# Two-layer hybrid block: differential attention, gated recurrence, convolutional gated feed-forward network

A Trainium2 kernel in raw Bass, and a series of changes to it. Each change is traced through the code, then its result is given.

The kernel keeps the activations transposed in SBUF and runs two layers, streaming the weights unit by unit from HBM into the two slots of `raw`. ScalarE rounds each unit into `wH`, GpSimd writes the remainder into `wL`, and TensorE multiplies with three products per block in `triple`. The first 40 slots of a layer interleave the projections with the recurrence levels, the attention steps and the norms, and the feed-forward part runs mostly in hardware loops. VectorE evicts units, applies the rotary embedding and updates `x`, while the sync queue loads weights and swaps half-heads into `swp`. Every order between engines is a counted semaphore, most with a per-layer base in `Signal.at`, and `Chain` orders VectorE against itself.

## The inputs

The reference program's inputs, by name, type and shape:

~~~text
x: float32 [1, 512, 1024]
positions: int32 [1, 512]
mix_norm_g: float32 [2, 1024]
w_in: float32 [2, 1024, 4096]
q_norm_g: float32 [2, 64]
k_norm_g: float32 [2, 64]
lam_q1: float32 [2, 64]
lam_k1: float32 [2, 64]
lam_q2: float32 [2, 64]
lam_k2: float32 [2, 64]
diff_out_g: float32 [2, 128]
hg_lb_logits: float32 [2, 2, 512]
hg_out_g: float32 [2, 128]
w_out: float32 [2, 1024, 1024]
ffn_norm_g: float32 [2, 1024]
w_up: float32 [2, 1024, 5632]
conv_w: float32 [2, 3, 5632]
conv_b: float32 [2, 5632]
w_down: float32 [2, 2816, 1024]
~~~

## The kernel

This version passes the check below. Parts that the changes do not touch are left out, as marked.

~~~python
from contextlib import ExitStack
import numpy as np
import concourse.bass as bass
from concourse import mybir
F32 = mybir.dt.float32
F32R = mybir.dt.float32r
I32 = mybir.dt.int32
U8 = mybir.dt.uint8
ALU = mybir.AluOpType
ACT = mybir.ActivationFunctionType
AX = mybir.AxisListType
P = 128
D = 1024
S = 512
DEPTH = 2
HEADS = 4
HD = 64
DFF = 2816
EPS = 1e-6
KT = D // P
TT = S // P
FT = DFF // P
UNIT = KT * P
N_IN, N_OUT, N_UP, N_DOWN = 32, 8, 2 * FT, FT
U_OUT = N_IN
U_UP = U_OUT + N_OUT
U_DOWN = U_UP + N_UP
UNITS = U_DOWN + N_DOWN
ROWS = FT - 4
U_TAIL = U_DOWN + ROWS
PARTS = {"dq": 0, "dk": 1, "dv": 2, "hq": 3, "zf": 4, "zb": 5, "hi": 6, "hg": 7}
ORDER = [("zf", 0), ("zf", 1), ("zb", 0), ("zb", 1), ("hq", 0), ("hq", 1),
# ... lines 33 to 36 left out
SLOTS = N_IN + N_OUT
AT = {unit: u for u, unit in enumerate(ORDER)}
GATES = [unit for unit in ORDER if unit[0] in ("zf", "zb")]
ROPES = [unit for unit in ORDER if unit[0] in ("dk", "dq")]
LEVELS = 11
ITEMS = 2 * (LEVELS + 1)
STEPS = 16
FIRST_ITEM, FIRST_STEP = 7, 17
STATS = {13: ("dk", 0), 14: ("dq", 0), 18: ("dk", 1), 19: ("dq", 1), 20: ("hgo", 0), 21: ("dk", 2), 22: ("dq", 2),
         23: ("hgo", 1), 24: ("dao", 0), 25: ("dk", 3), 26: ("dq", 3), 27: ("dao", 1), 30: ("dao", 2),
         31: ("hgo", 2), 32: ("hgo", 3), 34: ("dao", 3)}
JOB = {job: j for j, job in enumerate(STATS.values())}
OUT_HEADS = [("dao", 0), ("dao", 1), ("dao", 2), ("hgo", 0), ("hgo", 1), ("hgo", 2), ("hgo", 3), ("dao", 3)]
FINISH = {31: (0, 1), 32: (2, 3), 33: (4, 5), 34: (6, 7)}
LATE = 34
def item_of(s):
    n = s - FIRST_ITEM
    return n if 0 <= n < ITEMS else None
def step_of(s):
    a = s - FIRST_STEP
    return a if 0 <= a < STEPS else None
def tokens_of(s):
    return ORDER[s - 1] if 0 < s <= N_IN and ORDER[s - 1][0] in ("hi", "dv") else None
# ... lines 60 to 72 left out
X_BANK = [2, 3, 0, 1, 4, 5, 7, 6]
LEAD_HIGH = 6
C_IDENT = 0
C_MEAN_D = C_IDENT + P
C_MEAN_H = C_MEAN_D + P
C_FREQ = C_MEAN_H + P
C_LAM = C_FREQ + 1
C_OML = C_LAM + DEPTH
C_EPS = C_OML + DEPTH
C_LN8 = C_EPS + 1
NC = C_LN8 + 1
R_MIXG, R_FFNG, R_QG, R_KG, R_DAG, R_HGG = 0, 8, 16, 17, 18, 19
R_LAM = 20
R_QS, R_KS = 24, 25
R_CONV = 26
NR = R_CONV + 8 * (FT + 2)
class Signal:
    def __init__(self, sem, per):
        self.sem, self.per = sem, per
    def at(self, layer, n, step=None):
        at = layer * self.per + n
        return self.sem, at if step is None else step + at
class Chain:
    def __init__(self, eng, sem, base=0):
        self.eng, self.sem, self.base, self.n = eng, sem, base, 0
    def __call__(self, ins):
        ins.then_inc(self.sem, 1)
        self.n += 1
        self.eng.wait_ge(self.sem, self.base + self.n)
def build(nc, xT, wts, cst, msk, par, lbl, pos, outT):
# ... lines 103 to 106 left out
    def sb(name, shape, dt=F32, scope=ctx):
        return scope.enter_context(nc.sbuf_tensor(name, shape, dt))
    def sem(name):
        return ctx.enter_context(nc.semaphore(name))
    def signal(name, per):
        return Signal(sem(name), per)
    with ctx:
        M = sb("M", [P, 7 * P], U8)
# ... lines 115 to 123 left out
        hL = sb("hL", [P, KT, S], F32R)
        raw = sb("raw", [P, 2, UNIT])
        wH = sb("wH", [P, 2, UNIT], F32R)
        wL = sb("wL", [P, 2, UNIT], F32R)
        rms = sb("rms", [P, S])
        sq = sb("sq", [P, 2, S])
        rstd = sb("rstd", [P, 2, S])
        tmp = sb("tmp", [P, 2, S])
        cosT = sb("cosT", [P, S])
        sinT = sb("sinT", [P, S])
        C = sb("C", [P, NC])
        R = sb("R", [P, NR])
        sb("back", [P, 8])
        bank = [ctx.enter_context(nc.psum_tensor(f"bank{i}", [P, S], F32)) for i in range(8)]
        KK = sb("KK", [P, 2, HEADS * S], F32, mix)
        A = sb("A", [P, 2, TT, S], F32, mix)
        QQ = sb("QQ", [P, 2, HEADS * S], F32, mix)
        T = sb("T", [P, 2, HEADS * S], F32, mix)
        HI = sb("HI", [P, TT, S], F32, mix)
        V = sb("V", [P, TT, S], F32, mix)
        QO = sb("QO", [P, HEADS, S], F32, mix)
        K2 = sb("K2", [P, 2, S], F32, mix)
        E = sb("E", [P, 2, S], F32, mix)
        wT = sb("wT", [P, 2, TT, P], F32, mix)
        kx = sb("kx", [P, 2, S], F32, mix)
        swp = sb("swp", [P, 2, S], F32, mix)
        ev = sb("ev", [P, S], F32, mix)
        W = sb("W", [P, S], F32, mix)
# ... lines 152 to 180 left out
        hL_ready = signal("hL_ready", 16)
        unit_ev = signal("unit_ev", N_IN)
        z_sig = signal("z_sig", 8)
        z_done = signal("z_done", 8)
        bank6_full = signal("bank6_full", B6)
        bank6_free = signal("bank6_free", B6)
        swapped = [signal(f"swapped{c}", 4 * 64) for c in range(2)]
        squared = signal("squared", 16)
        rstd_ln = signal("rstd_ln", 16)
        rstd_ready = signal("rstd_ready", 16)
        scaled = signal("scaled", 16)
        hg_q = signal("hg_q", 20)
        hg_k = signal("hg_k", 16)
# ... lines 194 to 233 left out
        def cst_at(c, n=P):
            return C[:, c:c + n]
        def blocks(v, h):
            return v.rearrange("p (n two h) -> p n two h", two=2, h=h)
        def head(t, plane, hd, i=0, n=TT):
            return t[:, plane, hd * S + i * P:hd * S + (i + n) * P]
        def diag(r):
            return bass.AP(tensor=A[:].tensor, offset=r * TT * S, ap=[[2 * TT * S, P], [S + P, TT], [1, P]])
        def gs(hd):
            return T[:, hd // 2, (hd % 2) * S:(hd % 2 + 1) * S]
# ... lines 244 to 251 left out
        def unit_bank(u):
            return bank[4 if u == 0 else u % 2]
        def crossing(t, hd, i, h, left, n=1):
            side = HEADS * S * (1 if left == 0 else -1)
            return bass.AP(tensor=t[:].tensor, offset=left * HEADS * S + hd * S + i * P,
                           ap=[[2 * HEADS * S, P], [2 * h, n * P // (2 * h)], [side + h, 2], [1, h]])
        def rope_tile(kind, hd):
            return K2[:, hd % 2, :] if kind == "dk" else QO[:, hd, :]
        def out_head(kind, hd):
            return head(QQ, 0, hd) if kind == "hgo" else QO[:, hd, :]
        def input_high(act, k):
            act.activation(hH[:, k, :], x[:, k, :], ACT.Identity, scale=R[:, R_MIXG + k:R_MIXG + k + 1])\
               .then_inc(hH_ready.sem, 1)
        def low(dve, l, k, n, col):
            dve.wait_ge(*hH_ready.at(l, 8 * n + k + 1))
            dve.scalar_tensor_tensor(hL[:, k, :], x[:, k, :], R[:, col + k:col + k + 1], hH[:, k, :].bitcast(F32),
                                     ALU.mult, ALU.subtract).then_inc(hL_ready.sem, 1)
        def square_of(k):
            return rstd[:, 0, :] if k == 0 else (sq, tmp)[(k - 1) // 2 % 2][:, (k - 1) % 2, :]
        def add_square(eng, l, k, n):
            eng.wait_ge(*sq_ready.at(l, 8 * n + k + 1))
            if k + n > 1:
                eng.wait_ge(*sq_added.at(l, 7 * n + k - 1))
            eng.tensor_tensor(square_of(0), square_of(0), square_of(k), ALU.add).then_inc(sq_added.sem, 1)
        def load_params(sp_, row):
            sp_.dma_start(R[:], par[row].rearrange("a p n -> (a p) n")).then_inc(par_in.sem, 16)
        lraw, le, lp = sm[:, 0:2, :], sm[:, 2:4, :], sm[:, 4:6, :]
        lmax, lsum = sm[:, 6, :], sm[:, 7, :]
        with nc.Block() as block:
            @block.sync
            def _(sp_):
                load_params(sp_, slice(0, 1))
                for k in range(KT):
                    sp_.dma_start(x[:, k, :], xT[:, k, :]).then_inc(x_in[k], 16)
                sp_.dma_start(raw[:, 1, :], wts[1]).then_inc(raw_in[1].sem, 16)
                sp_.dma_start(posi, pos).then_inc(pos_in, 16)
                sp_.dma_start(M[:].bitcast(I32), msk).then_inc(masks_in, 16)
                def load(l, u):
                    sp_.wait_ge(*w_split.at(l, u - 1))
                    sp_.dma_start(raw[:, u % 2, :], wts[l * UNITS + u]).then_inc(raw_in[u % 2].sem, 16)
                def loads(l, first, end):
                    with sp_.Fori(first // 2, end // 2) as j:
                        for s in range(2):
                            sp_.wait_ge(*w_split.at(l, s - 1, j * 2))
                            row = wts[bass.ds(j * 2 + (l * UNITS + s), 1)].rearrange("a p n -> (a p) n")
                            sp_.dma_start(raw[:, s, :], row).then_inc(raw_in[s].sem, 16)
                def swap(l, n):
                    kind, hd = ROPES[n]
                    tile = K2 if kind == "dk" else QO
                    at = hd % 2 if kind == "dk" else hd
                    sp_.wait_ge(*unit_ev.at(l, AT[ROPES[n]] + 1))
                    if n >= 2:
                        sp_.wait_ge(*scaled.at(l, JOB[ROPES[n - 2]] + 1))
                    for p in range(0, P, HD // 2):
                        q = p ^ (HD // 2)
                        sp_.dma_start(swp[p:p + HD // 2, n % 2, :], tile[q:q + HD // 2, at, :]).then_inc(swapped[n % 2].sem, 16)
                for l in range(DEPTH):
                    for u in range(2, N_IN + 2):
                        load(l, u)
                        if u >= 3 and ORDER[u - 3] in ROPES:
                            swap(l, ROPES.index(ORDER[u - 3]))
                    loads(l, N_IN + 2, U_DOWN + 10)
                    if l + 1 < DEPTH:
                        sp_.wait_ge(dve_ffn, 3 * FT * (l + 1))
                        load_params(sp_, slice(l + 1, l + 2))
                    loads(l, U_DOWN + 10, UNITS + 2 if l + 1 < DEPTH else UNITS)
                for m_ in range(KT):
                    sp_.wait_ge(*x_upd.at(DEPTH - 1, KT + m_ + 1))
                    sp_.dma_start(outT[:, m_, :], x[:, m_, :]).then_inc(out_done, 16)
                sp_.wait_ge(out_done, 16 * KT)
            @block.gpsimd
            def _(pool):
                for l in range(DEPTH):
                    def split(u):
                        s = u % 2
                        pool.wait_ge(*w_high.at(l, u + 1))
                        for q in range(4):
                            at = slice(q * UNIT // 4, (q + 1) * UNIT // 4)
                            m = pool.tensor_tensor(wL[:, s, at], raw[:, s, at], wH[:, s, at].bitcast(F32), ALU.subtract)
                        m.then_inc(w_split.sem, 1)
                    def split_whole(u, s, step=None):
                        pool.wait_ge(*w_high.at(l, u + 1, step))
                        pool.tensor_tensor(wL[:, s, :], raw[:, s, :], wH[:, s, :].bitcast(F32), ALU.subtract)\
                            .then_inc(w_split.sem, 1)
                    def splits(first, end):
                        with pool.Fori(first // 2, end // 2) as j:
                            for s in range(2):
                                split_whole(s, s, j * 2)
                    def grow(pair, lv):
                        h = 2 ** (lv - 1)
                        tot = totals(pair, h)
                        pool.wait_ge(*lv_mm.at(l, 22 * pair + 2 * lv + 2))
                        pool.wait_ge(*hg_q.at(l, 10 * pair + lv + 1))
                        if pair + lv > 1:
                            pool.wait_ge(*hg_k.at(l, 8 * pair + lv - 1))
                        if lv == 2:
                            pool.wait_ge(*tot_ready.at(l, 7 * pair + 1))
                        if 1 < h < 128:
                            for d in range(2):
                                w = tot[:, d, :].rearrange("p (n two) -> p n two", two=2)
                                nxt = pool.tensor_tensor(totals(pair, 2 * h)[:, d, :], w[:, :, 0], w[:, :, 1], ALU.mult)
                            nxt.then_inc(tot_ready.sem, 1)
                        n = S // h
                        for half in range(2):
                            v = blocks(KK[:, half, pair * 2 * S:(pair + 1) * 2 * S], h)[:, :, half, :]
                            w = tot[:, half, :].rearrange("p (n two o) -> p n two o", two=2, o=1)[:, :, 1 - half, :]
                            last = pool.tensor_tensor(v, v, w.to_broadcast([P, n, h]), ALU.mult)
                        last.then_inc(hg_k.sem, 1)
                    if l == 0:
                        split_whole(0, 0)
                        split_whole(1, 1)
                    for s in range(SLOTS):
                        n = item_of(s)
                        if n is not None and 1 <= n % (LEVELS + 1) <= 8:
                            grow(*divmod(n, LEVELS + 1))
                        if s:
                            split(s + 1)
                        if s >= N_IN + 4:
                            for k in ((1, 2, 3), (4,), (5,), (6,))[s - N_IN - 4]:
                                add_square(pool, l, k, 1)
                    split_whole(U_UP + 1, 1)
                    add_square(pool, l, KT - 1, 1)
                    splits(U_UP + 2, U_TAIL + 2)
                    for j in range(4):
                        u = U_TAIL + 2 + j
                        if u < UNITS or l + 1 < DEPTH:
                            split_whole(u, u % 2)
                        if l + 1 < DEPTH:
                            for k in range(max(1, 2 * j), 2 * j + 2):
                                add_square(pool, l + 1, k, 0)
            @block.tensor
            def _(pe):
                for l in range(DEPTH):
                    def triple(out, s, a, rhs_h, rhs_l, first, last):
                        pe.matmul(out, wH[:, s, a:a + P], rhs_h, start=first, stop=False)
                        pe.matmul(out, wL[:, s, a:a + P], rhs_h, start=False, stop=False)
                        return pe.matmul(out, wH[:, s, a:a + P], rhs_l, start=False, stop=last)
                    def mean(n):
                        pe.wait_ge(*sq_added.at(l, 7 * n + 7))
                        pe.matmul(bank[5][:], cst_at(C_MEAN_D), square_of(0), start=True, stop=True).then_inc(sq_mean.sem, 1)
                    def lambdas():
                        pe.wait_ge(*lam_set.at(l, 1))
                        pe.matmul(bank[3][:, 0:2], cst_at(C_MEAN_D), lamc[:, 0:2], start=True, stop=True)\
                          .then_inc(lam_sum.sem, 1)
                    def column(u, out, ks, fresh=None):
                        for k in ks:
                            if fresh is not None:
                                pe.wait_ge(*hL_ready.at(l, 8 * fresh + k + 1))
                            m = triple(out, u % 2, k * P, hH[:, k, :], hL[:, k, :], k == 0, k == KT - 1)
                        return m
                    def bank6(use):
                        if BANK6[use]:
                            pe.wait_ge(*bank6_free.at(l, BANK6[use]))
                    def to_tokens(unit):
                        pe.wait_ge(*unit_ev.at(l, AT[unit] + 1))
                        bank6(("tokens", unit))
                        for i in range(TT):
                            m = pe.transpose(bank[6][:, i * P:i * P + P], ev[:, i * P:i * P + P], cst_at(C_IDENT))
                        m.then_inc(bank6_full.sem, 1)
                    def stat(job):
                        pe.wait_ge(*squared.at(l, JOB[job] + 1))
                        bank6(("stat", job))
                        pe.matmul(bank[6][:], cst_at(C_MEAN_H if job[0] in ("dk", "dq") else C_MEAN_D), sq[:, JOB[job] % 2, :],
                                  start=True, stop=True).then_inc(bank6_full.sem, 1)
                    def item(n):
                        pair, lv = divmod(n, LEVELS + 1)
                        if lv == LEVELS:
# ... lines 419 to 426 left out
                            return
                        pe.wait_ge(*hg_q.at(l, 10 * pair + min(lv, 9) + 1))
                        if 1 <= lv <= 7:
                            pe.wait_ge(*kx_ready.at(l, 7 * pair + lv))
                        elif lv:
                            pe.wait_ge(*hg_k.at(l, 8 * pair + min(lv, 9) - 1))
                        elif n == 0:
                            pe.wait_ge(*lam_exp.at(l, 1))
# ... lines 435 to 474 left out
                    def turn(a):
                        bank6(("turn", a))
                        pe.wait_ge(*w_ready.at(l, a + 1))
                        for k in range(TT):
                            m = pe.transpose(bank[6][:, k * P:k * P + P], W[:, k * P:k * P + P], cst_at(C_IDENT))
                        m.then_inc(bank6_full.sem, 1)
# ... lines 481 to 489 left out
                    def unit_half(u, half):
                        if half == 0:
                            if u == 0 and l:
                                pe.wait_ge(*x_upd.at(l - 1, KT + 5))
                            if u > 2:
                                pe.wait_ge(*unit_ev.at(l, u - 1))
                            pe.wait_ge(*w_split.at(l, u + 1))
                        out, fresh = unit_bank(u)[:], 0 if u == 0 else None
                        if half == 0:
                            column(u, out, range(4), fresh)
                            return
                        if u == 1:
                            column(u, out, range(4, 6), fresh)
                            mean(0)
                            lambdas()
                            column(u, out, range(6, KT), fresh).then_inc(w_used.sem, 1)
                            return
                        column(u, out, range(4, KT), fresh).then_inc(w_used.sem, 1)
                    def out_half(u, half):
                        j = u - U_OUT
                        if half == 0:
                            pe.wait_ge(*w_split.at(l, u + 1))
                        if j < 4:
                            p = 2 * j + half
                            pe.wait_ge(*yL_ready.at(l, p + 1))
                            for m_ in range(4):
                                if p == 0:
                                    if m_ == 0:
                                        pe.wait_ge(*oh_ready.at(l, HEADS))
                                    if m_ >= 2:
                                        pe.wait_ge(*unit_ev.at(l, N_IN - 3 + m_))
                                m = triple(bank[X_BANK[m_]][:], u % 2, half * S + m_ * P, yH[:, p, :], yL[:, p, :],
                                           p == 0, p == KT - 1)
# ... lines 523 to 533 left out
                    if l == 0:
                        pe.wait_ge(cst_in, 16)
                    for s in range(SLOTS):
                        if item_of(s) is not None:
# ... lines 538 to 554 left out
                    def pair(i, q, first):
                        for c in range(2):
                            u = U_UP + 2 * q + c
                            b = bank[2 * q + c]
                            pe.wait_ge(*w_split.at(l, u + 1, None if first else i * 4))
                            if first:
                                if (q, c) == (1, 0):
# ... lines 562 to 571 left out
                    def down(k, s, gh, gl, first=False):
                        at = (k, None) if first else (0, k)
                        pe.wait_ge(*w_split.at(l, U_DOWN + 1 + at[0], at[1]))
                        pe.wait_ge(*gL_ready.at(l, 1 + at[0], at[1]))
                        for n in range(KT):
# ... lines 577 to 588 left out
                    for j in range(4):
                        pe.wait_ge(*w_split.at(l, U_TAIL + j + 1))
                        for c in range(2):
                            for k in range(4):
                                at = slice((ROWS + k) * S, (ROWS + k + 1) * S)
                                m = triple(bank[2 * j + c][:], j % 2, (2 * k + c) * P, gH[:, at], gL[:, at], False, k == 3)
                            m.then_inc(*((w_used.sem, 1) if c else (wd_done.sem, 1)))
            @block.scalar
            def _(act):
                act.dma_start(raw[:, 0, :], wts[0]).then_inc(raw_in[0].sem, 16)
                act.dma_start(lraw, lbl).then_inc(bounds_in, 16)
                act.dma_start(C[:], cst).then_inc(cst_in, 16)
                act.wait_ge(pre_dve, 2 * DEPTH)
                act.activation(le, le, ACT.Exp).then_inc(pre_act, 1)
                act.wait_ge(*raw_in[0].at(0, 16))
                act.activation(wH[:, 0, :], raw[:, 0, :], ACT.Copy).then_inc(w_high.sem, 1)
                act.wait_ge(*par_in.at(0, 16))
                for l in range(DEPTH):
                    eps = cst_at(C_EPS, 1)
                    def high_now(u):
                        act.wait_ge(*raw_in[u % 2].at(l, 16 * (u // 2 + 1)))
                        if u >= 2:
                            act.wait_ge(*w_used.at(l, u - 1))
                        act.activation(wH[:, u % 2, :], raw[:, u % 2, :], ACT.Copy).then_inc(w_high.sem, 1)
                    def high_looped(u, j, n):
                        s = u % 2
                        act.wait_ge(*raw_in[s].at(l, 16 * (u // 2 + 1), j * (8 * n)))
                        act.wait_ge(*w_used.at(l, u - 1, j * n))
                        act.sem_inc(gate_w, 1)
                        act.activation(wH[:, s, :], raw[:, s, :], ACT.Copy).then_inc(w_high.sem, 1)
                    def square(l, n, k):
                        if k > 4:
                            act.wait_ge(*sq_added.at(l, 7 * n + k - 4))
                        act.activation(square_of(k), x[:, k, :], ACT.Square).then_inc(sq_ready.sem, 1)
                    def root(n):
                        act.wait_ge(*sq_mean.at(l, n + 1))
                        act.activation(rms[:], bank[5][:], ACT.Ln, bias=eps).then_inc(rms_ln.sem, 1)
                        act.wait_ge(*rms_ln.at(l, n + 1))
                        act.activation(rms[:], rms[:], ACT.Exp, scale=-0.5).then_inc(rms_ready.sem, 1)
                    def logs():
                        nc.scalar.preload_act_table_set("natural_log_exp_and_others")
                    def fin(job):
# ... lines 631 to 653 left out
                    def gate(i):
                        z, k = (head(t, 0 if GATES[i][0] == "zf" else 1, GATES[i][1]) for t in (T, KK))
                        act.wait_ge(*unit_ev.at(l, AT[GATES[i]] + 1))
                        act.activation(k, z, ACT.Sigmoid, scale=-1.0)
                        act.activation(z, z, ACT.Sigmoid).then_inc(z_sig.sem, 1)
                    def tokens(unit):
                        kind, hd = unit
                        use = BANK6[("tokens", unit)]
                        act.wait_ge(*bank6_full.at(l, use + 1))
                        dst = HI if kind == "hi" else V
                        act.activation(dst[:, :, hd * P:(hd + 1) * P], bank[6][:].rearrange("p (i c) -> p i c", i=TT), ACT.Copy)\
                           .then_inc(bank6_free.sem, 1)
                    def item(n):
# ... lines 667 to 692 left out
                        if lv <= 6:
# ... lines 694 to 697 left out
                            act.activation(kx[:].rearrange("p r t -> p (r t)").rearrange("p (n two h) -> p n two h", two=2, h=h),
                                           crossing(KK, 2 * pair, 0, h, 0, 2 * TT), ACT.Copy).then_inc(kx_ready.sem, 1)
                    def back(a):
                        use = BANK6[("turn", a)]
                        act.wait_ge(*bank6_full.at(l, use + 1))
# ... lines 703 to 714 left out
                    def head_out(hd):
                        act.wait_ge(*pv_mm.at(l, 4 * hd + 4))
                        act.activation(QO[:, hd, :], bank[7][:], ACT.Copy).then_inc(od_ready.sem, 1)
                    def high_out(p):
                        kind, hd = OUT_HEADS[p]
                        if p == 0:
                            act.wait_ge(*lv_mm.at(l, 44))
                        act.wait_ge(*(gated.at(l, hd + 1) if kind == "hgo" else scaled.at(l, JOB[(kind, hd)] + 1)))
                        act.activation(yH[:, p, :], out_head(kind, hd), ACT.Copy).then_inc(yH_ready.sem, 1)
                    def silus(first, end):
                        for hd in range(first, end):
                            act.wait_ge(*unit_ev.at(l, AT[("hg", hd)] + 1))
                            act.activation(gs(hd), gs(hd), ACT.Silu).then_inc(gs_done.sem, 1)
                        logs()
                    def norm_tile(k):
                        act.wait_ge(*x_upd.at(l, k + 1))
                        act.activation(hH[:, k, :], x[:, k, :], ACT.Identity,
                                       scale=R[:, R_FFNG + k:R_FFNG + k + 1]).then_inc(hH_ready.sem, 1)
                        square(l, 1, k)
                    if l == 0:
                        for k in range(KT):
                            act.wait_ge(x_in[k], 16)
                            input_high(act, k)
                            if k == 3:
                                high_now(1)
                        logs()
                        for k in range(KT):
                            square(l, 0, k)
                        act.wait_ge(cst_in, 16)
                    for s in range(SLOTS):
                        if s:
                            high_now(s + 1)
                        if s == 1:
                            root(0)
                            act.wait_ge(*lam_sum.at(l, 1))
                            act.activation(lamc[:, 2:4], bank[3][:, 0:2], ACT.Exp, scale=0.5 * D).then_inc(lam_exp.sem, 1)
                        if s - 1 in STATS and s - 1 != LATE:
                            fin(STATS[s - 1])
                        a = s - FIRST_STEP - 5
                        done = a // 4 if 0 <= a < STEPS and a % 4 == 0 else None
                        if done is not None and s != LATE:
                            head_out(done)
                        if s in STATS:
                            stat_square(STATS[s])
                        if s == LATE:
                            head_out(done)
                        if 0 < s <= N_IN and ORDER[s - 1] in GATES:
                            gate(GATES.index(ORDER[s - 1]))
                        if tokens_of(s) is not None:
                            tokens(tokens_of(s))
# ... lines 765 to 817 left out
                    if l + 1 < DEPTH:
                        logs()
                        act.wait_ge(*par_in.at(l + 1, 16))
                    for j in range(4):
                        for c in range(2):
                            if c and (U_TAIL + 2 + j < UNITS or l + 1 < DEPTH):
                                high_now(U_TAIL + 2 + j)
                            if l + 1 < DEPTH:
                                k = 2 * j + c
                                act.wait_ge(*x_upd.at(l, KT + k + 1))
                                input_high(act, k)
                                square(l + 1, 0, k)
            @block.vector
            def _(dve):
                ch = Chain(dve, pre_dve)
                dve.wait_ge(bounds_in, 16)
                ch(dve.tensor_copy(lmax, lraw[:, 0, :]))
                for l in range(1, DEPTH):
                    ch(dve.tensor_tensor(lmax, lmax, lraw[:, l, :], ALU.max))
                for l in range(DEPTH):
                    ch(dve.tensor_tensor(le[:, l, :], lraw[:, l, :], lmax, ALU.subtract))
                dve.wait_ge(pre_act, 1)
                ch(dve.tensor_copy(lsum, le[:, 0, :]))
                for l in range(1, DEPTH):
                    ch(dve.tensor_tensor(lsum, lsum, le[:, l, :], ALU.add))
                ch(dve.reciprocal(lsum, lsum))
                for l in range(DEPTH):
                    ch(dve.tensor_tensor(lp[:, l, :], le[:, l, :], lsum, ALU.mult))
                ch(dve.tensor_copy(lmax, lp[:, 0, :]))
                for l in range(DEPTH):
                    if l:
                        ch(dve.tensor_tensor(lmax, lmax, lp[:, l, :], ALU.add))
                    ch(dve.tensor_tensor(lball[:, l, :], lmax, lp[:, 0, :], ALU.subtract))
                    ch(dve.tensor_scalar(lball[:, l, :], lball[:, l, :], 0.0, 1.0 - 1e-4, ALU.max, ALU.min))
                ch = Chain(dve, dve_own)
                for l in range(DEPTH):
                    dve.wait_ge(*par_in.at(l, 16))
                    lv4 = R[:, R_LAM:R_LAM + 4].rearrange("p (a b) -> p a b", b=2)
                    dve.tensor_tensor(lamc[:, 0:2], lv4[:, :, 0], lv4[:, :, 1], ALU.mult).then_inc(lam_set.sem, 1)
                    if l == 0:
                        for k in range(KT):
                            low(dve, l, k, 0, R_MIXG)
                        for k in range(1, KT):
                            add_square(dve, l, k, 0)
                        dve.wait_ge(cst_in, 16)
                    lb = lball[:, l, :]
                    ch(dve.tensor_scalar(omlb[:], lb, -1.0, 1.0, ALU.mult, ALU.add))
                    ch(dve.tensor_copy(lamc[:, 4:5], C[:, C_LAM + l:C_LAM + l + 1]))
                    ch(dve.tensor_copy(lamc[:, 5:6], C[:, C_OML + l:C_OML + l + 1]))
                    ch(dve.tensor_tensor(dag[:], R[:, R_DAG:R_DAG + 1], lamc[:, 5:6], ALU.mult))
                    def rotary(part):
                        TWO_PI = 2 * np.pi
                        c1 = float(np.floor(TWO_PI * 2 ** 9) / 2 ** 9)
                        c2 = float(np.floor((TWO_PI - c1) * 2 ** 21) / 2 ** 21)
                        c3 = float(np.float32(TWO_PI - c1 - c2))
                        BIG = float(1.5 * 2 ** 23)
                        PI = float(np.nextafter(np.float32(np.pi), np.float32(0)))
# ... lines 875 to 887 left out
                        else:
# ... lines 889 to 891 left out
                            ch(dve.tensor_scalar(turns, turns, PI, -PI, ALU.min, ALU.max))
                            dve.tensor_scalar(ang, ang, PI, -PI, ALU.min, ALU.max).then_inc(angles, 1)
                    e30 = float(np.exp(30.0))
                    def evict(u):
# ... lines 896 to 920 left out
                    def rope(n):
                        kind, hd = ROPES[n]
                        j = JOB[ROPES[n]]
                        t, q, other = tmp[:, n % 2, :], rope_tile(kind, hd), swp[:, n % 2, :]
                        gain, gain_s = (R_QG, R_QS) if kind == "dq" else (R_KG, R_KS)
                        dve.wait_ge(*unit_ev.at(l, AT[ROPES[n]] + 1))
                        if n == 0 and l == 0:
                            dve.wait_ge(tables, 1)
                        ch(dve.scalar_tensor_tensor(t, q, R[:, gain:gain + 1], cosT[:], ALU.mult, ALU.mult))
                        dve.wait_ge(*swapped[n % 2].at(l, 64 * (n // 2 + 1)))
                        ch(dve.scalar_tensor_tensor(other, other, R[:, gain_s:gain_s + 1], sinT[:], ALU.mult, ALU.mult))
                        dve.wait_ge(*squared.at(l, j + 1))
                        ch(dve.tensor_tensor(q, t, other, ALU.add))
                        dve.wait_ge(*rstd_ready.at(l, j + 1))
                        dve.tensor_tensor(q, q, rstd[:, j % 2, :], ALU.mult).then_inc(scaled.sem, 1)
                    def norm(job):
# ... lines 937 to 944 left out
                    def gating(hd):
                        o = head(QQ, 0, hd)
                        dve.wait_ge(*gs_done.at(l, hd + 1))
                        dve.wait_ge(*scaled.at(l, JOB[("hgo", hd)] + 1))
                        dve.tensor_tensor(o, o, gs(hd), ALU.mult).then_inc(gated.sem, 1)
                    def low_out(p):
                        if p == 0:
                            dve.wait_ge(*oh_ready.at(l, HEADS))
                        dve.wait_ge(*yH_ready.at(l, p + 1))
                        dve.tensor_tensor(yL[:, p, :], out_head(*OUT_HEADS[p]), yH[:, p, :].bitcast(F32), ALU.subtract)\
                           .then_inc(yL_ready.sem, 1)
                    def forget(i):
# ... lines 957 to 963 left out
                        ch(dve.tensor_scalar(f, f, 1.0, None, ALU.min))
                        dve.tensor_scalar(k, k, omlb[:, n:n + 1], None, ALU.mult).then_inc(z_done.sem, 1)
                    def prep(pair):
                        cols = slice(pair * 2 * S, (pair + 1) * 2 * S)
# ... lines 968 to 986 left out
                    def grow(pair, lv):
                        cols = slice(pair * 2 * S, (pair + 1) * 2 * S)
                        if lv == 0:
                            dve.wait_ge(*hg_q.at(l, 10 * pair + 1))
                            dve.wait_ge(*lv_mm.at(l, 22 * pair + 2))
                            dve.tensor_tensor(QQ[:, 1, cols], QQ[:, 1, cols], T[:, 0, cols], ALU.mult).then_inc(hg_q.sem, 1)
                        if 1 <= lv <= 8:
                            h = 2 ** (lv - 1)
                            dve.wait_ge(*lv_mm.at(l, 22 * pair + 2 * lv + 2))
                            dve.wait_ge(*hg_q.at(l, 10 * pair + lv + 1))
                            if lv > 1:
                                dve.wait_ge(*tot_ready.at(l, 7 * pair + lv - 1))
                            for half in range(2):
                                v = blocks(QQ[:, half, cols], h)[:, :, half, :]
                                w = totals(pair, h)[:, 1 - half, :].rearrange("p (n two o) -> p n two o", two=2, o=1)
                                last = dve.tensor_tensor(v, v, w[:, :, 1 - half, :].to_broadcast([P, S // h, h]), ALU.mult)
                            last.then_inc(hg_q.sem, 1)
                        if lv == 1:
                            dve.wait_ge(*hg_q.at(l, 10 * pair + 3))
                            dve.wait_ge(*hg_k.at(l, 8 * pair + 1))
                            for d in range(2):
                                w = totals(pair, 1)[:, d, :].rearrange("p (n two) -> p n two", two=2)
                                nxt = dve.tensor_tensor(totals(pair, 2)[:, d, :], w[:, :, 0], w[:, :, 1], ALU.mult)
                            nxt.then_inc(tot_ready.sem, 1)
                    def row_max(a):
                        dve.wait_ge(*sc_mm.at(l, a + 1))
                        for c in range(2):
                            m = dve.tensor_reduce(sm[:, a, c:c + 1], bank[4 + c][:], axis=AX.X, op=ALU.max, negate=True)
                        m.then_inc(neg_max.sem, 1)
                    def combine(a):
                        dve.wait_ge(*exps.at(l, a + 1))
                        ch(dve.reciprocal(sm[:, a, 4:6], sm[:, a, 2:4]))
                        ch(dve.tensor_tensor(sm[:, a, 6:7], sm[:, a, 5:6], lamc[:, 7:8], ALU.mult))
                        ch(dve.tensor_scalar(E[:, 0, :], E[:, 0, :], sm[:, a, 4:5], None, ALU.mult))
                        if a:
                            dve.wait_ge(*bank6_full.at(l, BANK6[("turn", a - 1)] + 1))
                        dve.scalar_tensor_tensor(W[:], E[:, 1, :], sm[:, a, 6:7], E[:, 0, :], ALU.mult, ALU.add)\
                           .then_inc(w_ready.sem, 1)
                    for s in range(N_IN + 4):
                        if 0 < s <= N_IN:
                            evict(s - 1)
                        if s == 4:
                            dve.wait_ge(*lam_exp.at(l, 1))
                            ch(dve.tensor_tensor(lamc[:, 6:7], lamc[:, 3:4], lamc[:, 2:3], ALU.subtract))
                            ch(dve.tensor_tensor(lamc[:, 7:8], lamc[:, 6:7], lamc[:, 4:5], ALU.subtract))
                        if step_of(s - 1) is not None:
                            combine(step_of(s - 1))
                        n = item_of(s)
# ... lines 1035 to 1047 left out
                        if l and 0 < s <= N_IN and ORDER[s - 1] in GATES:
                            forget(GATES.index(ORDER[s - 1]))
                        if s in (6, 18):
                            prep(s // 18)
# ... lines 1052 to 1055 left out
                        if job in ROPES:
                            rope(ROPES.index(job))
                        elif job is not None:
                            norm(job)
                        if s == LATE:
                            low_out(KT - 1)
                        if l == 0 and s in (7, 8, 10):
                            rotary((7, 8, 10).index(s))
                    for m_ in range(KT):
                        if m_ < 3:
                            dve.wait_ge(*wo_done.at(l, m_ + 1))
                        else:
                            dve.wait_ge(*w_used.at(l, U_OUT + m_ + 1))
                        dve.tensor_tensor(x[:, m_, :], x[:, m_, :], bank[X_BANK[m_]][:], ALU.add).then_inc(x_upd.sem, 1)
                        if 1 <= m_ < 4:
                            low(dve, l, m_ - 1, 1, R_FFNG)
# ... lines 1072 to 1076 left out
                    def pair(i, q, first, own):
# ... lines 1078 to 1080 left out
                        for c, dst in enumerate((ua, uv)):
# ... lines 1082 to 1085 left out
                            dve.scalar_tensor_tensor(dst[:, q, 0:S - 1], uu[:, q, c, 1:S], w(2), dst[:, q, 0:S - 1],
                                                     ALU.mult, ALU.add).then_inc(conv_done.sem, 1)
                        dve.wait_ge(*silu_done.at(l, q + 1, i * 2))
                        dve.wait_ge(*conv_done.at(l, 2 * q + 2, i * 4))
# ... lines 1090 to 1106 left out
                    for m_ in range(KT):
                        j, c = divmod(m_, 2)
                        dve.wait_ge(*(w_used.at(l, U_TAIL + j + 1) if c else wd_done.at(l, j + 1)))
                        dve.tensor_tensor(x[:, m_, :], x[:, m_, :], bank[m_][:], ALU.add).then_inc(x_upd.sem, 1)
                        if l + 1 < DEPTH:
                            low(dve, l + 1, m_, 0, R_MIXG)
# ... lines 1113 to 1128 left out
def masks():
    i = np.arange(P)
    return np.concatenate([((i[:, None] // h) ^ 1) == i[None, :] // h for h in 2 ** np.arange(7)], axis=1)\
        .astype(np.uint8).view(np.int32)
def columns(w):
    d, r, n = w.shape
    return w.reshape(d, KT, P, n // P, P).transpose(0, 3, 2, 1, 4).reshape(d, n // P, P, KT * P)
def kernel(**inputs):
# ... lines 1137 to 1168 left out
    aps = {k: nc.dram_tensor(k, a.shape, mybir.dt.from_np(a.dtype), kind="ExternalInput").ap() for k, a in arrays.items()}
    out = nc.dram_tensor("outT", (P, KT, S), F32, kind="ExternalOutput").ap()
# ... lines 1171 to 1175 left out
~~~

## The check

Each version is built for the chip and then run in the instruction-level simulator with its race detector on. The run must end, and the outputs must be finite and agree with the reference within bounds. A version can fail by a data race (a PSUM bank conflict among them), a semaphore race, a deadlock, NaN or inf, wrong values, a read of memory that it has not written, or a refusal by the build. The simulator fills memory that was never written with NaN and refuses most reads of bytes that still belong to an earlier tile.

## Change 1, to the kernel above

~~~diff
--- before.py
+++ after.py
@@ -358,18 +358,20 @@
                             last = pool.tensor_tensor(v, v, w.to_broadcast([P, n, h]), ALU.mult)
                         last.then_inc(hg_k.sem, 1)
                     if l == 0:
-                        split_whole(0, 0)
-                        split_whole(1, 1)
+                        pool.wait_ge(*w_split.at(l, 2))
                     for s in range(SLOTS):
                         n = item_of(s)
                         if n is not None and 1 <= n % (LEVELS + 1) <= 8:
                             grow(*divmod(n, LEVELS + 1))
-                        if s:
+                        if 0 < s < N_IN + 3:
                             split(s + 1)
+                        elif s:
+                            split_whole(s + 1, (s + 1) % 2)
                         if s >= N_IN + 4:
-                            for k in ((1, 2, 3), (4,), (5,), (6,))[s - N_IN - 4]:
+                            for k in ((1,), (2, 3), (4,), (5,))[s - N_IN - 4]:
                                 add_square(pool, l, k, 1)
                     split_whole(U_UP + 1, 1)
+                    add_square(pool, l, KT - 2, 1)
                     add_square(pool, l, KT - 1, 1)
                     splits(U_UP + 2, U_TAIL + 2)
                     for j in range(4):
@@ -498,7 +500,7 @@
                         if half == 0:
                             column(u, out, range(4), fresh)
                             return
-                        if u == 1:
+                        if u == (1 if l else 2):
                             column(u, out, range(4, 6), fresh)
                             mean(0)
                             lambdas()
~~~

The change replaces GpSimd's splits of units 0 and 1 with a wait, makes some later splits whole, regroups its `add_square` calls, and moves layer 0's `mean(0)` and `lambdas()` to unit 2. Two things are to be checked: whether some engine writes `wL` for units 0 and 1 and raises `w_split` to 2, and whether unit 2 reaches `mean(0)` without needing `root(0)`.

GpSimd's first instruction in layer 0 is now `pool.wait_ge(*w_split.at(l, 2))`, a wait for 2. The removed calls `split_whole(0, 0)` and `split_whole(1, 1)` wrote both slots of `wL` and supplied counts 1 and 2. The diff adds no such write or increment on another engine. GpSimd's next increment is in `split(2)`, in slot 1, behind this wait on the same queue. `w_split` stays at 0, and GpSimd waits for itself.

The others close in behind it. TensorE's unit 0 waits for `w_split` at 1. The sync queue's `load(0, 2)` also waits for 1, so `raw_in[0]` stays at 16. ScalarE finishes `wH` for units 0 and 1, then `high_now(2)` waits for `raw_in[0]` at 32. The unwritten `wL` is a second fault, but TensorE stops before any matmul reads it.

Unit 2 would wait only for `w_split` at 3, since `u > 2` is false, and ScalarE issues `high_now(2)` before `root(0)`. `mean(0)` has no circle of its own there, but it is never reached: the kernel deadlocks.

Verdict: it deadlocks.

Result: the version deadlocked.

~~~text
DeadlockException: Deadlock detected!
simulate(): machine quiescent with 5 timeline(s) still parked — deadlock:
  Core 0: PL waits for an instruction of its own.
  The program has branches, so an instruction said to be still to come may never run.
  Core 0: PL is stuck at I-410 (EventSemaphore, just before kernel.py:330): w_split (Sem104) is 0 and must be >= 2. PL I-414 (TensorTensor, kernel.py:330) would add 1, but comes 4 instructions after this wait, on the same engine; 89 more instructions would add to it.
  Core 0: PE is stuck at I-1096 (EventSemaphore, just before kernel.py:388): w_split (Sem104) is 0 and must be >= 1. PL I-414 (TensorTensor, kernel.py:330) would add 1, but comes 4 instructions after I-410, where PL is stuck; 89 more instructions would add to it.
[cut]
~~~

## Change 2, to the kernel above

~~~diff
--- before.py
+++ after.py
@@ -184,7 +184,7 @@
         z_done = signal("z_done", 8)
         bank6_full = signal("bank6_full", B6)
         bank6_free = signal("bank6_free", B6)
-        swapped = [signal(f"swapped{c}", 4 * 64) for c in range(2)]
+        swapped = signal("swapped", 8 * 64)
         squared = signal("squared", 16)
         rstd_ln = signal("rstd_ln", 16)
         rstd_ready = signal("rstd_ready", 16)
@@ -304,7 +304,7 @@
                         sp_.wait_ge(*scaled.at(l, JOB[ROPES[n - 2]] + 1))
                     for p in range(0, P, HD // 2):
                         q = p ^ (HD // 2)
-                        sp_.dma_start(swp[p:p + HD // 2, n % 2, :], tile[q:q + HD // 2, at, :]).then_inc(swapped[n % 2].sem, 16)
+                        sp_.dma_start(swp[p:p + HD // 2, n % 2, :], tile[q:q + HD // 2, at, :]).then_inc(swapped.sem, 16)
                 for l in range(DEPTH):
                     for u in range(2, N_IN + 2):
                         load(l, u)
@@ -927,7 +927,7 @@
                         if n == 0 and l == 0:
                             dve.wait_ge(tables, 1)
                         ch(dve.scalar_tensor_tensor(t, q, R[:, gain:gain + 1], cosT[:], ALU.mult, ALU.mult))
-                        dve.wait_ge(*swapped[n % 2].at(l, 64 * (n // 2 + 1)))
+                        dve.wait_ge(*swapped.at(l, 64 * (n + 1)))
                         ch(dve.scalar_tensor_tensor(other, other, R[:, gain_s:gain_s + 1], sinT[:], ALU.mult, ALU.mult))
                         dve.wait_ge(*squared.at(l, j + 1))
                         ch(dve.tensor_tensor(q, t, other, ALU.add))
~~~

The change replaces the two `swapped` semaphores, chosen by the parity of `n`, with one that counts all eight swaps of a layer. Two things are to be checked: whether `swapped` at `64 * (n + 1)` implies that all four DMAs of swap `n` have landed in `swp`, and whether the per-layer base of `8 * 64` equals the increments made in a layer.

Each `swap` issues four DMAs, one per 32 partitions, and each adds 16 to `swapped`, so a swap is worth 64. Before them it waits for `unit_ev` of its own unit and, under `if n >= 2:`, for `scaled` of swap `n - 2`. For swap 1 that guard is false, and nothing in `swap` waits for the four DMAs of swap 0. Both swaps can be in flight on the one semaphore.

In `rope(0)` VectorE waits for `swapped` at 64 and then reads `swp[:, 0, :]`. A 32-partition DMA spreads over 16 engines that finish independently, each adding 1 as its share lands. With 63 increments from swap 0 and one from swap 1 the wait passes while a share of plane 0 is missing. The Trainium skill's page "DMA: Bandwidth & Descriptors" describes this partial fill. The count of 64 does not imply that swap 0 has landed: a semaphore race, and on a chip a read of stale bytes.

The base itself is right: `ROPES` holds `dk` and `dq` for four heads, and 8 swaps of 64 make 512, equal to `8 * 64`.

Verdict: it fails with a semaphore race.

Result: the version failed with a semaphore race.

~~~text
SemaphoreRace: DVE (I-7081) waits for semaphore $122 swapped >= 64, which can be met by SP (I-93) (incremented it to 16), SP (I-94) (incremented it to 32), SP (I-95) (incremented it to 48), SP (I-96) (incremented it to 64) and also by SP (I-100) (incremented it to 80), SP (I-101) (incremented it to 96), SP (I-102) (incremented it to 112), SP (I-103) (incremented it to 128): on hardware the wait may pass after either.
~~~

## Change 3, to the kernel above

~~~diff
--- before.py
+++ after.py
@@ -829,34 +829,40 @@
                                 square(l + 1, 0, k)
             @block.vector
             def _(dve):
-                ch = Chain(dve, pre_dve)
+                pre = Chain(dve, pre_dve)
                 dve.wait_ge(bounds_in, 16)
-                ch(dve.tensor_copy(lmax, lraw[:, 0, :]))
+                pre(dve.tensor_copy(lmax, lraw[:, 0, :]))
                 for l in range(1, DEPTH):
-                    ch(dve.tensor_tensor(lmax, lmax, lraw[:, l, :], ALU.max))
+                    pre(dve.tensor_tensor(lmax, lmax, lraw[:, l, :], ALU.max))
                 for l in range(DEPTH):
-                    ch(dve.tensor_tensor(le[:, l, :], lraw[:, l, :], lmax, ALU.subtract))
-                dve.wait_ge(pre_act, 1)
-                ch(dve.tensor_copy(lsum, le[:, 0, :]))
-                for l in range(1, DEPTH):
-                    ch(dve.tensor_tensor(lsum, lsum, le[:, l, :], ALU.add))
-                ch(dve.reciprocal(lsum, lsum))
-                for l in range(DEPTH):
-                    ch(dve.tensor_tensor(lp[:, l, :], le[:, l, :], lsum, ALU.mult))
-                ch(dve.tensor_copy(lmax, lp[:, 0, :]))
-                for l in range(DEPTH):
-                    if l:
-                        ch(dve.tensor_tensor(lmax, lmax, lp[:, l, :], ALU.add))
-                    ch(dve.tensor_tensor(lball[:, l, :], lmax, lp[:, 0, :], ALU.subtract))
-                    ch(dve.tensor_scalar(lball[:, l, :], lball[:, l, :], 0.0, 1.0 - 1e-4, ALU.max, ALU.min))
+                    pre(dve.tensor_tensor(le[:, l, :], lraw[:, l, :], lmax, ALU.subtract))
+                def split(u):
+                    dve.wait_ge(*w_high.at(0, u + 1))
+                    dve.tensor_tensor(wL[:, u, :], raw[:, u, :], wH[:, u, :].bitcast(F32), ALU.subtract).then_inc(w_split.sem, 1)
+                def bounds():
+                    dve.wait_ge(pre_act, 1)
+                    pre(dve.tensor_copy(lsum, le[:, 0, :]))
+                    for l in range(1, DEPTH):
+                        pre(dve.tensor_tensor(lsum, lsum, le[:, l, :], ALU.add))
+                    pre(dve.reciprocal(lsum, lsum))
+                    for l in range(DEPTH):
+                        pre(dve.tensor_tensor(lp[:, l, :], le[:, l, :], lsum, ALU.mult))
+                    pre(dve.tensor_copy(lmax, lp[:, 0, :]))
+                    for l in range(DEPTH):
+                        if l:
+                            pre(dve.tensor_tensor(lmax, lmax, lp[:, l, :], ALU.add))
+                        pre(dve.tensor_tensor(lball[:, l, :], lmax, lp[:, 0, :], ALU.subtract))
+                        pre(dve.tensor_scalar(lball[:, l, :], lball[:, l, :], 0.0, 1.0 - 1e-4, ALU.max, ALU.min))
                 ch = Chain(dve, dve_own)
                 for l in range(DEPTH):
                     dve.wait_ge(*par_in.at(l, 16))
                     lv4 = R[:, R_LAM:R_LAM + 4].rearrange("p (a b) -> p a b", b=2)
                     dve.tensor_tensor(lamc[:, 0:2], lv4[:, :, 0], lv4[:, :, 1], ALU.mult).then_inc(lam_set.sem, 1)
                     if l == 0:
+                        split(0)
                         for k in range(KT):
                             low(dve, l, k, 0, R_MIXG)
+                        split(1)
                         for k in range(1, KT):
                             add_square(dve, l, k, 0)
                         dve.wait_ge(cst_in, 16)
~~~

The change moves the later part of VectorE's bound computation into a function `bounds()` and adds VectorE splits of units 0 and 1 to layer 0. Two things are to be checked: whether `lball` is written before the instruction that computes `omlb` reads it, and whether `wL` has one writer and `w_split` one increment for each of units 0 and 1.

The writes of `lball` now stand inside `bounds()`. The diff defines that function and adds no call of it, and the kernel had no such name to call. VectorE still executes `ch(dve.tensor_scalar(omlb[:], lb, -1.0, 1.0, ALU.mult, ALU.add))` in layer 0, so it would read an `lball` that was never written. That read stands behind `split(0)`, eight `low` calls, `split(1)`, seven `add_square` calls and a wait for `cst_in`.

VectorE's `split(0)` waits for `w_high` at 1 and writes `wL[:, 0, :]`. GpSimd's `split_whole(0, 0)` is unchanged: it waits for the same `w_high` at 1 and writes the same region. Both follow ScalarE's write of `wH`, and neither waits for the other, so `wL` has two unordered writers. This data race is met before the read of `lball`, which comes later on VectorE's queue.

Units 0 and 1 together raise `w_split` by 4, not 2. The two splits of unit 0 alone reach 2, which lets `load(0, 3)` overwrite `raw[:, 1, :]` with unit 1 unsplit, a harm on a chip too.

Verdict: it fails with a data race.

Result: the version failed with a data race.

~~~text
RaceCondition: Single-core race (core 0)
WRITE(wL) without proper synchronization with prior op WRITE(wL) which is DVE instruction #6, but this WRITE is only synchronized with DVE instructions through #4.
Prior Instruction I-6850 : DVE TensorTensor wait:S[w_high]>=1 out=[dt.float32r@wL_set:[[2048, 128], [1, 1024]]] in=[dt.float32@raw_set:[[2048, 128], [1, 1024]], dt.float32@wH_set:[[2048, 128], [1, 1024]]] op=AluOpType.subtract  update:S[w_split]++1
Current Instruction I-410 :  PL TensorTensor wait:S[w_high]>=1 out=[dt.float32r@wL_set:[[2048, 128], [1, 1024]]] in=[dt.float32@raw_set:[[2048, 128], [1, 1024]], dt.float32@wH_set:[[2048, 128], [1, 1024]]] op=AluOpType.subtract  update:S[w_split]++1
~~~

## Change 4, to the kernel above

~~~diff
--- before.py
+++ after.py
@@ -498,7 +498,7 @@
                         if half == 0:
                             column(u, out, range(4), fresh)
                             return
-                        if u == 1:
+                        if u == (1 if l else 2):
                             column(u, out, range(4, 6), fresh)
                             mean(0)
                             lambdas()
~~~

The change makes TensorE issue `mean(0)` and `lambdas()` inside unit 2 instead of unit 1 in layer 0, and leaves later layers as they were. Two things are to be checked: whether TensorE can reach `mean(0)` in unit 2 without a wait that depends on `root(0)`, and whether `bank[5]` and `bank[3]` are free of other accesses at the new place.

`unit_half(2, 0)` in layer 0 waits only for `w_split` at 3, since `u > 2` is false. That count comes from GpSimd's `split(2)`, which waits for `w_high` at 3 from ScalarE's `high_now(2)`. In ScalarE's slot 1 `high_now(s + 1)` stands before `root(0)`, and it asks for `raw_in[0]` at 32 and `w_used` at 1, unit 0's end. `mean(0)` waits for `sq_added` at 7, the seven `add_square` calls VectorE makes ahead of its slot loop, and `lam_set` is raised earlier still. None of these depends on `root(0)`.

Units 0, 1 and 2 use banks 4, 1 and 0, while `mean` writes `bank[5]` and `lambdas` writes `bank[3]`. By the Trainium skill's page "PSUM — Partial Sum Buffer" a starting matmul clears bits in its own bank only, so unit 2's half-built sum survives. ScalarE reads `bank[5]` after `sq_mean` and `bank[3]` after `lam_sum`. Items start at slot 7, and item 0 waits for `lam_exp`, raised by the `bank[3]` read, which ScalarE issues after `root(0)` has waited for `rms_ln`. Both reads are finished before the items; attention steps start at slot 17.

Verdict: it passes the check.

Result: the version passed the check.
